# A change to a kernel

A Trainium2 kernel in Tile for eight cores. Each change is traced through the code before it is run; then its result is given, and at the end why.

## The inputs

From the reference program:

~~~python
D_MODEL = 1024
BATCH = 1
SEQ = 1024
DEPTH = 1
N_HEADS = 8
HEAD_DIM = 64
V_DIM = 2 * HEAD_DIM
ATTN_QK = N_HEADS * 2 * HEAD_DIM
ATTN_V = N_HEADS * V_DIM
Q_BLOCK = 128
POOL_WINDOWS = (2, 4, 8, 16)
N_POOL_GROUPS = len(POOL_WINDOWS)
POOL_GROUP_IN = 128
POOL_IN = N_POOL_GROUPS * POOL_GROUP_IN
POOL_GROUP_OUT = D_MODEL // N_POOL_GROUPS
N_BRANCHES = 2
IN_COLS = 2 * ATTN_QK + ATTN_V + POOL_IN + N_BRANCHES * D_MODEL
D_FF = -(-8 * D_MODEL // (3 * 256)) * 256
ALPHA = (2 * DEPTH) ** 0.25
BETA = (8 * DEPTH) ** -0.25
LN_EPS = 1e-5
RMS_EPS = 1e-5
N_MOD = 6
kernel_name = "hybrid_diffattn_multipool_deepnorm_block"
_first_inputs = setup_float32
_drawn_inputs = setup_float32
def setup_float32(seed: int = 0) -> dict:
    key = jax.random.key(0)
    ks = jax.random.split(key, 20)
    n = jax.random.normal
    f32 = jnp.float32
    L, D = DEPTH, D_MODEL
    return {
        "x": n(ks[0], (BATCH, SEQ, D), f32),
        "c": n(ks[1], (BATCH, D), f32),
        "w_ada": n(ks[2], (L, D, N_MOD * D), f32) * (0.5 * D ** -0.5),
        "b_ada": n(ks[3], (L, N_MOD * D), f32) * 0.01,
        "w_in": n(ks[4], (L, D, IN_COLS), f32) * D ** -0.5,
        "lambda_q1": n(ks[5], (L, HEAD_DIM), f32) * 0.1,
        "lambda_k1": n(ks[6], (L, HEAD_DIM), f32) * 0.1,
        "lambda_q2": n(ks[7], (L, HEAD_DIM), f32) * 0.1,
        "lambda_k2": n(ks[8], (L, HEAD_DIM), f32) * 0.1,
        "sub_g": 1.0 + 0.02 * n(ks[9], (L, V_DIM), f32),
        "w_pool": n(ks[10], (L, N_POOL_GROUPS, POOL_GROUP_IN, POOL_GROUP_OUT), f32) * POOL_GROUP_IN ** -0.5,
        "pool_scale": 1.0 + 0.1 * n(ks[11], (L, D), f32),
        "w_out": n(ks[12], (L, D, D), f32) * (BETA * D ** -0.5),
        "ln1_g": 1.0 + 0.02 * n(ks[13], (L, D), f32),
        "ln1_b": 0.02 * n(ks[14], (L, D), f32),
        "w_ffn_in": n(ks[15], (L, D, 2 * D_FF), f32) * D ** -0.5,
        "w_ffn_out": n(ks[16], (L, D_FF, D), f32) * (BETA * D_FF ** -0.5),
        "ln2_g": 1.0 + 0.02 * n(ks[17], (L, D), f32),
        "ln2_b": 0.02 * n(ks[18], (L, D), f32),
    }
def setup_float32(seed=0):
    import zlib
    import numpy as np
    out = dict(_first_inputs(seed))
    spreads = {}
    factors = {'b_ada': 8.0,
     'lambda_q1': 200.0,
     'lambda_k1': 8.0,
     'lambda_q2': 8.0,
     'lambda_k2': 8.0,
     'sub_g': 46.866,
     'pool_scale': 24.286,
     'ln1_g': 21.752,
     'ln1_b': 21.79,
     'ln2_g': 24.916,
     'ln2_b': 24.381,
     'w_ffn_in': 4.001,
     'w_ffn_out': 3.888}
    for name, (base, spread) in spreads.items():
        noise = np.random.default_rng([zlib.crc32(name.encode()), seed]).standard_normal(out[name].shape)
        drawn = base * np.exp(spread * noise) if base else spread * noise
        out[name] = __import__('jax').numpy.asarray(drawn.astype(out[name].dtype))
    for name, factor in factors.items():
        out[name] = (out[name] * factor).astype(out[name].dtype)
    return out
def setup_float32(seed=0):
    import zlib
    import numpy as np
    out = dict(_drawn_inputs(seed))
    spreads = {}
    factors = {'sub_g': 2.883, 'ln1_b': 2.696, 'ln2_g': 2.98, 'ln2_b': 2.963}
    for name, (base, spread) in spreads.items():
        noise = np.random.default_rng([zlib.crc32(name.encode()), seed]).standard_normal(out[name].shape)
        drawn = base * np.exp(spread * noise) if base else spread * noise
        out[name] = __import__('jax').numpy.asarray(drawn.astype(out[name].dtype))
    for name, factor in factors.items():
        out[name] = (out[name] * factor).astype(out[name].dtype)
    return out
def setup_inputs():
    return {k: jnp.asarray(v).astype(jnp.bfloat16) for k, v in setup_float32(0).items()}
~~~

## The kernel

This version passes the check below. Lines that stand in the diff are not repeated here, as marked.

~~~python
import numpy as np
import ml_dtypes
import concourse.bass as bass
import concourse.tile as tile
from concourse import mybir
F32 = mybir.dt.float32
BF = mybir.dt.bfloat16
AF = mybir.ActivationFunctionType
OP = mybir.AluOpType
AX = mybir.AxisListType
ALPHA = 2.0 ** 0.25
GROUPS = [list(range(8))]
DFF = 2816
def input_shard_spec():
    all8 = ("core_a", "core_b", "hbm")
    return {
        "c": (None, all8),
        "w_ada": (None, all8, None),
        "w_pool": (None, ("core_a", "core_b"), None, "hbm"),
        "pool_scale": (None, all8),
    }
def _tables():
    bf = ml_dtypes.bfloat16
    ident = np.eye(128, dtype=np.float32).astype(bf)
    qaug = np.zeros((8, 24, 1024), np.float32)
# ... lines 26 to 32 stand in the diff
        sl = 2.0 ** (-(c + 1))
        for i in range(8):
            cols = slice(128 * i, 128 * (i + 1))
            qaug[c, 3 * i, cols] = sl * loc
            qaug[c, 3 * i + 1, cols] = 1.0
            qaug[c, 3 * i + 2, cols] = 1.0
            for j in range(8):
                sg = float(np.sign(i - j))
                kc = slice(128 * j, 128 * (j + 1))
                kaug[c, 3 * i, kc] = -sg
                kaug[c, 3 * i + 1, kc] = -sl * 128 * abs(i - j)
                kaug[c, 3 * i + 2, kc] = sl * sg * loc
        diag[c] = -sl * np.abs(loc[:, None] - loc[None, :])
        half = (2, 4, 8, 16)[c // 2] // 2
        lo = np.clip(t - half, 0, 1024)
        hi = np.clip(t + half, 0, 1024)
# ... lines 49 to 70 stand in the diff
    KB = 1024
    from contextlib import ExitStack
    es = ExitStack()
    with es:
        P = es.enter_context(tc.tile_pool(name="P", bufs=1))
        big = es.enter_context(tc.tile_pool(name="big", bufs=2, space=bass.MemoryType.PSUM))
        sm = es.enter_context(tc.tile_pool(name="sm", bufs=4, space=bass.MemoryType.PSUM))
        D = es.enter_context(tc.tile_pool(name="D", bufs=1, space=bass.MemoryType.DRAM))
        es.enter_context(tc.manual_schedule(engines={E_.PE, E_.DVE, E_.Activation, E_.SP, E_.Pool}))
        def pbig():
            return big.tile([128, 1024], F32, name="pb", tag="pb")
        def psm(shape, dt=F32):
            return sm.tile(shape, dt, name="ps", tag="ps")
        blocks = [list(range(a, min(a + 4, 22))) for a in range(0, 22, 4)]
        w1 = [[P.tile([128, 8, 128 * len(b)], BF, name=f"w1_{j}_{g}") for g in range(2)] for j, b in enumerate(blocks)]
        ident = P.tile([128, 128], BF, name="ident")
        xo = P.tile([128, 1024], BF, name="xo")
        modc = P.tile([128, 48], F32, name="modc")
        g1b = P.tile([128, 1024], F32, name="g1b")
        rows = {n: P.tile([128, 1024], BF, name="row_" + n) for n in ("ln1_g", "ln1_b")}
        rv = P.tile([128, 8, 128], BF, name="rv")
        mhalf = P.tile([128, 8], F32, name="mhalf")
        moddr = D.tile([48, 128], F32, name="moddr")
        M_cm = tc.tile_pool(name="M", bufs=1)
        M = M_cm.__enter__()
        E_cm = tc.tile_pool(name="E", bufs=1, side="right")
        E = E_cm.__enter__()
        wada = E.tile([128, 6144], BF, name="wada", offset=0)
        hT = E.tile([128, 8, 1024], BF, name="hT", offset=16 * KB)
        win = [E.tile([128, 8, 128], BF, name=f"win{n}", offset=(32 + 2 * n) * KB) for n in range(3)]
        wug = E.tile([128, 8, 384], BF, name="wug", offset=38 * KB)
        xt = [E.tile([128, 1024], BF, name=f"x{t}", offset=(44 + 2 * t) * KB) for t in range(8)]
        xown = E.tile([128, 1024], BF, name="xown", offset=12 * KB)
        wo = E.tile([128, 8, 1024], BF, name="wo", offset=44 * KB)
        cc = M.tile([128, 1], BF, name="cc")
        bad = M.tile([48, 128], BF, name="bad")
        identf = M.tile([128, 128], F32, name="identf")
        qA = M.tile([128, 1024], BF, name="qA")
        qB = M.tile([128, 1024], BF, name="qB")
        kA = M.tile([128, 1024], BF, name="kA")
# ... lines 111 to 117 stand in the diff
        wps = M.tile([128, 128], BF, name="wps")
        psc = M.tile([128, 128], BF, name="psc")
        gsrc = M.tile([128, 18], F32, name="gsrc")
        gall = M.tile([128, 8, 18], F32, name="gall")
        gsrc2 = M.tile([128, 32], F32, name="gsrc2")
        gall2 = M.tile([128, 8, 32], F32, name="gall2")
        wadav = ins["w_ada"][0]
        S.dma_start(out=cc[:], in_=ins["c"][0].rearrange("(p o) -> p o", o=1))
        for h in range(2):
            SY.dma_start(out=wada[:, h * 1024:(h + 1) * 1024], in_=wadav[:, h * 1024:(h + 1) * 1024])
        pid = SY.partition_id()
# ... lines 129 to 145 stand in the diff
        S.activation(dum[:], gsrc[:, 0:1], AF.Tanh)
        dum2 = M.tile([128, 1], F32, name="dum2")
# ... lines 148 to 156 stand in the diff
        V.tensor_copy(cf[:], cc[:])
        S.activation(ct[:], cf[:], AF.Tanh, scale=0.5)
        V.scalar_tensor_tensor(ct[:], ct[:], 1.0, cf[:], OP.add, OP.mult)
        V.tensor_scalar(ca[:], ct[:], 0.5, None, OP.mult)
        pm = psm([128, 16])
        for j in range(16):
            T.matmul(pm[:, j:j + 1], wada[:, j * 128:(j + 1) * 128], ca[:], start=True, stop=True)
        st0 = M.tile([128, 2, 6], F32, name="st0")
# ... lines 165 to 174 stand in the diff
        T.transpose(pb_[:], bad[:], ident[0:48, 0:48])
        badT = M.tile([128, 48], F32, name="badT")
# ... lines 177 to 182 stand in the diff
        SY.dma_start(out=qA[64:88, :], in_=pidrow(d_qaug))
        SY.dma_start(out=qB[0:24, :], in_=pidrow(d_qaug))
        load_win(2)
        for h in range(2):
            SY.dma_start(out=wada[:, 2048 + h * 2048:4096 + h * 2048], in_=wadav[:, 2048 + h * 2048:4096 + h * 2048])
        SY.dma_start(out=diag[:], in_=pidrow(d_diag))
# ... lines 189 to 195 stand in the diff
        SY.dma_start(out=psc[:], in_=ins["pool_scale"][0].partition_broadcast(128))
        SY.dma_start(out=wp[:], in_=ins["w_pool"][0].rearrange("o c e -> (o c) e"))
        SY.dma_start(out=identf[:], in_=d_identf[:, :])
        xv = x.rearrange("(i s b) d -> i s b d", i=8, s=8)
        for i in range(8):
            SY.dma_start(out=xo[16 * i:16 * i + 16, :], in_=xv[i, ds(pid, 1), :, :].rearrange("o b d -> (o b) d"))
        wov = ins["w_out"][0].rearrange("(k p) n -> p k n", p=128)
        for k in range(0, 8, 2):
            SY.dma_start(out=wo[:, k:k + 2, :], in_=wov[:, k:k + 2, :])
        for n in rows:
            SY.dma_start(out=rows[n][:], in_=ins[n][0].partition_broadcast(128))
        w1v = ins["w_ffn_in"][0].rearrange("(k p) c -> p k c", p=128)
        def load_w1(j):
            a = blocks[j][0] * 128
            n = len(blocks[j]) * 128
            for g in range(2):
                for k in range(0, 8, 4):
# ... lines 213 to 222 stand in the diff
                for j in range(4):
                    T.transpose(pt[:, j * 128:(j + 1) * 128], xt[4 * h + j][:, k * 128:(k + 1) * 128], ident[:])
                dst = hT[:, k, h * 512:(h + 1) * 512]
                if k % 2 == 1:
                    S.activation(dst, pt[:], AF.Identity, bias=modc[:, k:k + 1], scale=modc[:, 8 + k:9 + k])
                else:
                    V.tensor_scalar(dst, pt[:], modc[:, 8 + k:9 + k], modc[:, k:k + 1], OP.mult, OP.add)
        def qk(n, h):
            a, b, sc = ((qA, qB, 0.125), (kA, kB, 1.0))[n]
            pq = psm([128, 512])
            for k in range(8):
                T.matmul(pq[:], win[n][:, k, :], hT[:, k, h * 512:(h + 1) * 512], start=(k == 0), stop=(k == 7))
            hs = slice(h * 512, (h + 1) * 512)
            S.activation(a[0:64, hs], pq[0:64, :], AF.Copy, scale=sc)
            V.tensor_scalar(b[64:128, hs], pq[64:128, :], sc, None, OP.mult)
        for t in range(4):
            norm(t)
        trans(0)
# ... lines 241 to 248 stand in the diff
        th = M.tile([128, 8, 256], BF, name="th")
        sgA = M.tile([128, 8, 128], BF, name="sgA")
        pgt = M.tile([128, 8, 128], BF, name="pgt")
        pTs = M.tile([128, 8, 128], BF, name="pTs")
        def vproj(h):
            pv = psm([128, 4, 128])
            for j in range(4):
                t = 4 * h + j
                for k in range(8):
                    T.matmul(pv[:, j, :], hT[:, k, t * 128:(t + 1) * 128], win[2][:, k, :], start=(k == 0), stop=(k == 7))
            if h == 0:
                S.activation(vv[:, 0:4, :], pv[:], AF.Copy)
            else:
                V.tensor_copy(vv[:, 4:8, :], pv[:])
        lp = M.tile([128, 2, 64], F32, name="lp")
        ls = M.tile([128, 2], F32, name="ls")
        nlam = M.tile([128, 1], F32, name="nlam")
        subh = M.tile([128, 128], BF, name="subh")
        def small_prep():
            V.tensor_tensor(lp[:, 0, :], lamv[:, 0, :], lamv[:, 1, :], OP.mult)
            V.tensor_tensor(lp[:, 1, :], lamv[:, 2, :], lamv[:, 3, :], OP.mult)
            V.tensor_reduce(ls[:], lp[:], AX.X, OP.add)
            S.activation(ls[:], ls[:], AF.Exp)
            V.tensor_tensor(nlam[:], ls[:, 1:2], ls[:, 0:1], OP.subtract)
            V.tensor_scalar(nlam[:], nlam[:], -0.2, None, OP.add)
            V.tensor_scalar(subh[:], subg[:], 0.4, None, OP.mult)
            V.tensor_tensor(wps[:], wp[:], psc[:], OP.mult)
        def mod_rest():
            pm2 = psm([128, 32])
            for j in range(32):
                T.matmul(pm2[:, j:j + 1], wada[:, (16 + j) * 128:(17 + j) * 128], ca[:], start=True, stop=True)
# ... lines 280 to 286 stand in the diff
            pr_ = psm([48, 128])
            T.matmul(pr_[:], modc[:], identf[:], start=True, stop=True)
            mrow = M.tile([48, 128], F32, name="mrow")
# ... lines 290 to 300 stand in the diff
        st = {}
        def qkmm(i, m):
            q_, k_ = ((qA, kA), (qB, kB))[m]
            qs = slice(i * 128, (i + 1) * 128)
            ps = pbig()
            for h in range(2):
                isd = (i // 4 == h)
                T.matmul(ps[:, h * 512:(h + 1) * 512], q_[:, qs], k_[:, h * 512:(h + 1) * 512], start=True, stop=not isd)
                if isd:
                    T.matmul(ps[:, qs], ident[:], diag[:], start=False, stop=True)
            st[i, "ps", m] = ps
        def smax(i, m):
            if m == 0:
                st[i, "nm"] = A.tile([128, 2], F32, name="nm", bufs=3)
                st[i, "sm"] = A.tile([128, 2], F32, name="sums", bufs=3)
            V.tensor_reduce(st[i, "nm"][:, m:m + 1], st[i, "ps", m][:], AX.X, OP.max, negate=True)
        def sexp(i, m):
            pe = A.tile([128, 1024], BF, name=f"p{m}")
            S.activation(pe[:], st[i, "ps", m][:], AF.Exp, bias=st[i, "nm"][:, m:m + 1], accum_out=st[i, "sm"][:, m:m + 1])
            st[i, "p", m] = pe
        def ugp(i):
            pu = psm([128, 384])
            for k in range(8):
                T.matmul(pu[:], hT[:, k, i * 128:(i + 1) * 128], wug[:, k, :], start=(k == 0), stop=(k == 7))
            st[i, "pu"] = pu
        def ugp_evac(i):
# ... lines 327 to 334 stand in the diff
            cf_ = A.tile([128, 1], F32, name="cf_")
            V.reciprocal(rr[:], s_[:, 1:2])
# ... lines 337 to 344 stand in the diff
        def atrans(i):
            pa = psm([128, 8, 128], BF)
            for j in range(8):
                T.transpose(pa[:, j, :], st[i, "p", 0][:, j * 128:(j + 1) * 128], ident[:])
            st[i, "pa"] = pa
            st[i, "aT"] = (A.tile([128, 4, 128], BF, name="aT0"), A.tile([128, 4, 128], BF, name="aT1"))
        def acopyA(i):
            S.activation(st[i, "aT"][1][:], st[i, "pa"][:, 4:8, :], AF.Copy)
        def acopyV(i):
            V.tensor_copy(st[i, "aT"][0][:], st[i, "pa"][:, 0:4, :])
        def av(i):
            po = psm([128, 128])
# ... lines 357 to 362 stand in the diff
            G.tensor_scalar(ss[:], ss[:], st[i, "es"][:], None, OP.add)
            G.tensor_tensor(ss[:], ss[:], mhalf[:, 0:1], OP.pow)
            st[i, "ss"] = ss
        def pool1(i):
            srcs = []
            if i > 0:
                srcs.append((i - 1, 0))
            srcs.append((i, 1 if i == 0 else (3 if i == 7 else 2)))
            if i < 7:
                srcs.append((i + 1, 4))
# ... lines 373 to 433 stand in the diff
        w2 = [E.tile([128, 1024], BF, name=f"w2_{b}", offset=2 * b * KB) for b in range(22)]
        w2v = ins["w_ffn_out"][0].rearrange("(k p) n -> p k n", p=128)
        for j, blk in enumerate(blocks):
            for b in blk:
# ... lines 438 to 493 stand in the diff
            blk = blocks[j]
            n = len(blk) * 128
            pgq = psm([128, 512])
# ... lines 497 to 505 stand in the diff
            V.scalar_tensor_tensor(tht[:, 0:n], tht[:, 0:n], 1.0, pgq[:, 0:n], OP.add, OP.mult)
            V.tensor_tensor(act[:, 0:n], tht[:, 0:n], puq[:, 0:n], OP.mult)
            acts[j] = act
        def ffn2(j, hh):
            for h in hh:
                hs = slice(h * 512, (h + 1) * 512)
                for bi, b in enumerate(blocks[j]):
                    T.matmul(py2[:, hs], acts[j][:, bi * 128:(bi + 1) * 128], w2[b][:, hs], start=(b == 0), stop=(b == 21))
        for j in range(len(blocks)):
            ffn1(j)
# ... lines 516 to 532 stand in the diff
            inc = cg.remote_dma_broadcast_einops(gath[:], ob[:], remote_sem=rg, repeat="R p f -> S p R f")
            cg.wait_inc(rg, inc, acquire=[gath[:]])
        ov = out[0].rearrange("(i s b) d -> i b s d", i=8, s=8)
        for i in range(8):
            (SY if i % 2 == 0 else S).dma_start(out=ov[i], in_=gath[16 * i:16 * i + 16, :, :])
        E_cm.__exit__(None, None, None)
~~~

## The check

Each version is built for the chip and then run in the instruction-level simulator with its race detector on. The run must end, and the outputs must be finite and agree with the reference within bounds. A version can fail by a data race, a semaphore race, a deadlock, NaN or inf, wrong values, a read of memory that it has not written, or a refusal by the build. The simulator fills memory that was never written with NaN and refuses most reads of bytes that still belong to an earlier tile. Tile gives a tile its slot at its first write; tiles of one tag take their slots in the order in which the code first writes them, while other ready work may be reordered; a deadlock over slots is found when the kernel is built. The race detector takes semaphore waits and drains, with what follows from them, as order. Queue order serves between TensorE's matmuls and transposes, except in the row-tile case below; on another engine it does not order a compute instruction's write after an earlier compute instruction's read, whatever the distance. It also counts as data races, when nothing orders them, two engines on one PSUM bank and 32-partition quadrant, reads included; two matmuls from different row tiles of one tiling mode into one bank and quadrant; and two Pool instructions in which different Q7 cores both read or both write the same 16 partitions, the cores being counted from each operand's start partition. A wait on an engine's compute instruction covers its earlier compute instructions. Most reads of SBUF or PSUM bytes last written under another tensor's name are refused, padding included.

## Change 1, to the kernel above

~~~diff
--- before.py
+++ after.py
@@ -26,7 +26,6 @@
     kaug = np.zeros((8, 24, 1024), np.float32)
     diag = np.zeros((8, 128, 128), np.float32)
     band = np.zeros((8, 128, 5 * 128), np.float32)
-    invc = np.zeros((8, 128, 8), np.float32)
     loc = np.arange(128)
     t = np.arange(1024)
     for c in range(8):
@@ -49,22 +48,21 @@
         cnt = (hi - lo).astype(np.float32)
         full = ((t[:, None] >= lo[None, :]) & (t[:, None] < hi[None, :])).astype(np.float32)
         full -= np.diag(cnt)
+        full *= 0.5 / cnt[None, :]
         for b, (j, i) in enumerate([(0, 1), (0, 0), (1, 1), (7, 7), (2, 1)]):
             band[c, :, b * 128:(b + 1) * 128] = full[j * 128:(j + 1) * 128, i * 128:(i + 1) * 128]
-        invc[c] = (1.0 / cnt).reshape(8, 128).T
-    return ident, qaug.astype(bf), kaug.astype(bf), diag.astype(bf), band.astype(bf), invc
+    return ident, qaug.astype(bf), kaug.astype(bf), diag.astype(bf), band.astype(bf)
 def kernel(tc, ins, outs):
     nc = tc.nc
     V, S, T, G, SY = nc.vector, nc.scalar, nc.tensor, nc.gpsimd, nc.sync
     ds = bass.ds
-    ident_np, qaug_np, kaug_np, diag_np, band_np, invc_np = _tables()
+    ident_np, qaug_np, kaug_np, diag_np, band_np = _tables()
     d_ident = nc.inline_tensor(ident_np, name="c_ident")
     d_identf = nc.inline_tensor(np.eye(128, dtype=np.float32), name="c_identf")
     d_qaug = nc.inline_tensor(qaug_np, name="c_qaug")
     d_kaug = nc.inline_tensor(kaug_np, name="c_kaug")
     d_diag = nc.inline_tensor(diag_np, name="c_diag")
     d_band = nc.inline_tensor(band_np, name="c_band")
-    d_invc = nc.inline_tensor(0.5 * invc_np, name="c_invc")
     out = outs[0]
     x = ins["x"][0]
     E_ = mybir.EngineType
@@ -111,7 +109,6 @@
         kB = M.tile([128, 1024], BF, name="kB")
         diag = M.tile([128, 128], BF, name="diag")
         band = M.tile([128, 640], BF, name="band")
-        invc = M.tile([128, 8], F32, name="invc")
         lamv = M.tile([128, 4, 64], BF, name="lamv")
         subg = M.tile([128, 128], BF, name="subg")
         wp = M.tile([128, 128], BF, name="wp")
@@ -129,17 +126,15 @@
         SY.dma_start(out=xown[:], in_=x[ds(pid * 128, 128), :])
         S.dma_start(out=ident[:], in_=d_ident[:, :])
         S.dma_start(out=bad[:], in_=ins["b_ada"][0].rearrange("(j p) -> j p", p=128))
-        for t in range(8):
+        for t in range(4):
             SY.dma_start(out=xt[t][:], in_=x[t * 128:(t + 1) * 128, :])
         win_v = ins["w_in"][0].rearrange("(k p) c -> p k c", p=128)
         offs = [pid * 128, pid * 128 + 1024, pid * 128 + 2048, (pid // 2) * 128 + 3072, pid * 128 + 3584, pid * 128 + 4608]
         def load_win(n):
             dst = win[n][:] if n < 3 else wug[:, :, (n - 3) * 128:(n - 2) * 128]
-            SY.dma_start(out=dst, in_=win_v[:, :, ds(offs[n], 128)])
+            return SY.dma_start(out=dst, in_=win_v[:, :, ds(offs[n], 128)])
         def pidrow(src):
             return src[ds(pid, 1), :, :].rearrange("o r c -> (o r) c")
-        load_win(1)
-        load_win(0)
         G.memset(mhalf[:], -0.5)
         V.memset(gsrc[:], 1.0)
         dum = M.tile([128, 1], F32, name="dum")
@@ -148,9 +143,12 @@
         G.tensor_tensor(dum2[:], gsrc[:, 0:1], mhalf[:, 0:1], OP.pow)
         for z in (kA, kB, qA, qB):
             V.memset(z[:], 0.0)
-        def rsqrt(o, i, n=1):
-            G.tensor_scalar(o, i, 1e-5, None, OP.add)
-            G.tensor_tensor(o, o, mhalf[:, 0:n], OP.pow)
+        def rsqrt(o, i, eps=1e-5):
+            G.tensor_scalar(o, i, eps, None, OP.add)
+            G.tensor_tensor(o, o, mhalf[:, 0:1], OP.pow)
+        def after(inst, dep):
+            tc.add_manual_dep(inst.ins, dep.ins.name, mybir.DependencyInfo(
+                mybir.DependencyClass.Sync, mybir.DependencyReason.DATA), reason="keep the DMA queue clear")
         cf = M.tile([128, 1], F32, name="cf")
         ct = M.tile([128, 1], F32, name="ct")
         ca = M.tile([128, 1], BF, name="ca")
@@ -165,10 +163,11 @@
         for h in range(2):
             V.bn_stats(st0[:, h, :], xown[:, h * 512:(h + 1) * 512])
         V.bn_aggr(gsrc[:, 16:18], st0[:].rearrange("p a b -> p (a b)"))
-        V.tensor_copy(gsrc[:, 0:16], pm[:])
-        colm_cm = tc.collective(replica_groups=GROUPS, shared_outs=[gall[:], gall2[:]], sems=2)
+        rsqrt(gsrc[:, 17:18], gsrc[:, 17:18])
+        gate = V.tensor_copy(gsrc[:, 0:16], pm[:])
+        colm_cm = tc.collective(replica_groups=GROUPS, shared_outs=[gall[:], gall2[:], rv[:]], sems=3)
         colm = colm_cm.__enter__()
-        rs1, rs2 = colm.sems
+        rs1, rs2, rs = colm.sems
         inc1 = colm.remote_dma_broadcast_einops(gall[:], gsrc[:], remote_sem=rs1, repeat="R p f -> S p R f")
         colm.wait_inc(rs1, inc1, acquire=[gall[:]])
         pb_ = psm([128, 48], BF)
@@ -177,6 +176,10 @@
         V.tensor_copy(badT[:], pb_[:])
         for n in (1, 4):
             V.tensor_scalar(badT[:, 8 * n:8 * n + 8], badT[:, 8 * n:8 * n + 8], 1.0, None, OP.add)
+        after(load_win(1), gate)
+        for t in range(4, 8):
+            SY.dma_start(out=xt[t][:], in_=x[t * 128:(t + 1) * 128, :])
+        load_win(0)
         for a, b in ((kA, kB), ):
             SY.dma_start(out=a[64:88, :], in_=pidrow(d_kaug))
             SY.dma_start(out=b[0:24, :], in_=pidrow(d_kaug))
@@ -189,7 +192,6 @@
         for n in range(3, 6):
             load_win(n)
         SY.dma_start(out=band[:], in_=pidrow(d_band))
-        SY.dma_start(out=invc[:], in_=pidrow(d_invc))
         for n, k in enumerate(("lambda_q1", "lambda_k1", "lambda_q2", "lambda_k2")):
             SY.dma_start(out=lamv[:, n, :], in_=ins[k][0].partition_broadcast(128))
         SY.dma_start(out=subg[:], in_=ins["sub_g"][0].partition_broadcast(128))
@@ -213,10 +215,8 @@
                     SY.dma_start(out=w1[j][g][:, k:k + 4, :], in_=w1v[:, k:k + 4, g * DFF + a:g * DFF + a + n])
         V.tensor_reduce(modc[:, 0:16], gall[:, :, 0:16].rearrange("p r j -> p j r"), AX.X, OP.add)
         V.tensor_tensor(modc[:, 0:16], modc[:, 0:16], badT[:, 0:16], OP.add)
-        rsx = M.tile([128, 8], F32, name="rsx")
-        rsqrt(rsx[:], gall[:, :, 17:18].rearrange("p r o -> p (r o)"), 8)
         def norm(t):
-            V.tensor_scalar(xt[t][:], xt[t][:], gall[:, t, 16:17], rsx[:, t:t + 1], OP.subtract, OP.mult)
+            V.tensor_scalar(xt[t][:], xt[t][:], gall[:, t, 16:17], gall[:, t, 17:18], OP.subtract, OP.mult)
         def trans(h):
             for k in range(8):
                 pt = psm([128, 512], BF)
@@ -241,8 +241,8 @@
         for t in range(4, 8):
             norm(t)
         qk(1, 0)
+        qk(0, 0)
         trans(1)
-        qk(0, 0)
         qk(1, 1)
         vv = M.tile([128, 8, 128], BF, name="vv")
         uu = M.tile([128, 8, 128], BF, name="uu")
@@ -280,7 +280,6 @@
             S.activation(gsrc2[:], pm2[:], AF.Copy)
             inc2 = colm.remote_dma_broadcast_einops(gall2[:], gsrc2[:], remote_sem=rs2, repeat="R p f -> S p R f")
             colm.wait_inc(rs2, inc2, acquire=[gall2[:]])
-            colm_cm.__exit__(None, None, None)
         def mod_rows():
             V.tensor_reduce(modc[:, 16:48], gall2[:].rearrange("p r j -> p j r"), AX.X, OP.add)
             V.tensor_tensor(modc[:, 16:48], modc[:, 16:48], badT[:, 16:48], OP.add)
@@ -290,11 +289,9 @@
             V.tensor_copy(mrow[:], pr_[:])
             SY.dma_start(out=moddr[:], in_=mrow[:])
             SY.dma_start(out=g1b[:], in_=modf[2048:3072].partition_broadcast(128))
+        def scale_g1():
+            G.tensor_scalar(g1b[:], g1b[:], 1.0 / ALPHA, None, OP.mult)
         modf = moddr[:].rearrange("r f -> (r f)")
-        vproj(0)
-        vproj(1)
-        mod_rest()
-        col = None
         A_cm = tc.tile_pool(name="A", bufs=2)
         A = A_cm.__enter__()
         RC = 128.0 ** -0.5
@@ -327,8 +324,8 @@
             pu = st[i, "pu"]
             S.activation(uu[:, i, :], pu[:, 0:128], AF.Copy)
             S.activation(th[:, i, :], pu[:, 128:384], AF.Tanh, scale=0.5)
-            G.tensor_scalar(th[:, i, :], th[:, i, :], 1.0, None, OP.add)
             G.tensor_tensor(sgA[:, i, :], th[:, i, 0:128], subh[:], OP.mult)
+            G.tensor_tensor(sgA[:, i, :], sgA[:, i, :], subh[:], OP.add)
         def comb(i):
             s_ = st[i, "sm"]
             rr = A.tile([128, 1], F32, name="rr")
@@ -337,8 +334,7 @@
             V.tensor_scalar(cf_[:], s_[:, 0:1], rr[:], nlam[:], OP.mult, OP.mult)
             p0, p1 = st[i, "p", 0], st[i, "p", 1]
             V.tensor_scalar(p1[:], p1[:], cf_[:], None, OP.mult)
-            G.tensor_tensor(p0[:, 768:1024], p0[:, 768:1024], p1[:, 768:1024], OP.add)
-            V.tensor_tensor(p0[:, 0:768], p0[:, 0:768], p1[:, 0:768], OP.add)
+            V.tensor_tensor(p0[:], p0[:], p1[:], OP.add)
             es_ = A.tile([128, 1], F32, name="es_")
             G.tensor_scalar(es_[:], s_[:, 0:1], s_[:, 0:1], 1e-5, OP.mult, OP.mult)
             st[i, "es"] = es_
@@ -357,6 +353,8 @@
             for j in range(8):
                 T.matmul(po[:], st[i, "aT"][j // 4][:, j % 4, :], vv[:, j, :], start=(j == 0), stop=(j == 7))
             st[i, "po"] = po
+        def rms(i):
+            po = st[i, "po"]
             sq = A.tile([128, 128], F32, name="sq")
             ss = A.tile([128, 1], F32, name="ss")
             S.activation(sq[:], po[:], AF.Square, scale=RC, accum_out=ss[:])
@@ -373,61 +371,83 @@
             pp = psm([128, 128])
             for n, (j, b) in enumerate(srcs):
                 T.matmul(pp[:], uu[:, j, :], band[:, b * 128:(b + 1) * 128], start=(n == 0), stop=(n == len(srcs) - 1))
-            S.activation(pTs[:, i, :], pp[:], AF.Copy)
+            st[i, "pp"] = pp
+        def pool1e(i):
+            S.activation(pTs[:, i, :], st[i, "pp"][:], AF.Copy)
         def pool2(i):
             p2 = psm([128, 128])
             T.matmul(p2[:], pTs[:, i, :], wps[:], start=True, stop=True)
-            V.scalar_tensor_tensor(pgt[:, i, :], p2[:], invc[:, i:i + 1], th[:, i, 128:256], OP.mult, OP.mult)
+            V.scalar_tensor_tensor(pgt[:, i, :], th[:, i, 128:256], 1.0, p2[:], OP.add, OP.mult)
         tot = [0]
         def mix(i):
             mx = A.tile([128, 128], BF, name="mx")
             mxb = A.tile([128, 128], BF, name="mxb")
             V.scalar_tensor_tensor(mx[:], st[i, "po"][:], st[i, "ss"][:], sgA[:, i, :], OP.mult, OP.mult)
             V.tensor_tensor(mxb[:], mx[:], pgt[:, i, :], OP.add)
-            tot[0] += cx.remote_dma_broadcast_einops(
+            tot[0] += colm.remote_dma_broadcast_einops(
                 rv[16 * i:16 * i + 16, :, :], mxb[:], remote_sem=rs, rearrange="R (S b) c -> S b R c")
-        cx_cm = tc.collective(replica_groups=GROUPS, shared_outs=[rv[:]], sems=1)
-        cx = cx_cm.__enter__()
-        (rs,) = cx.sems
         for i in range(10):
-            if i < 8:
+            new, c1, c2 = i < 8, 1 <= i < 9, 2 <= i
+            if new:
                 qkmm(i, 0)
                 smax(i, 0)
                 sexp(i, 0)
-            if 2 <= i:
+            if i == 0:
+                qkmm(i, 1)
+                smax(i, 1)
+                vproj(0)
+                vproj(1)
+            if c2:
+                av(i - 2)
+            if new:
+                ugp(i)
+                ugp_evac(i)
+            if c2:
+                rms(i - 2)
                 pool2(i - 2)
             if i == 0:
+                sexp(i, 1)
                 qk(0, 1)
                 small_prep()
-            if i < 8:
-                ugp(i)
-                ugp_evac(i)
-            if 1 <= i < 9:
+                mod_rest()
+            if c1:
                 comb(i - 1)
-            if i < 8:
+            if new and i:
                 qkmm(i, 1)
-            if 2 <= i:
-                mix(i - 2)
-            if i < 8:
                 smax(i, 1)
-                sexp(i, 1)
-            if 1 <= i < 9:
+            if c1:
                 atrans(i - 1)
+                pool1(i - 1)
                 acopyA(i - 1)
                 acopyV(i - 1)
-                pool1(i - 1)
-                av(i - 1)
+                pool1e(i - 1)
+            if new and i:
+                sexp(i, 1)
+            if c2:
+                mix(i - 2)
+            if i == 3:
+                scale_g1()
             if i == 1:
                 mod_rows()
                 for j in range(4):
                     load_w1(j)
-        cx.wait_inc(rs, tot[0], acquire=[rv[:]])
-        cx_cm.__exit__(None, None, None)
+        colm.wait_inc(rs, tot[0], acquire=[rv[:]])
+        colm_cm.__exit__(None, None, None)
         A_cm.__exit__(None, None, None)
         M_cm.__exit__(None, None, None)
         F = es.enter_context(tc.tile_pool(name="F", bufs=1, reuse_waits="tile"))
+        EPSA = 1e-5 / ALPHA ** 2
+        HS = [slice(0, 512), slice(512, 1024)]
+        pr = psm([128, 4, 128], BF)
+        pr2 = psm([128, 4, 128], BF)
+        for j in range(8):
+            T.transpose((pr, pr2)[j // 4][:, j % 4, :], rv[:, j, :], ident[:])
+        mT = F.tile([128, 4, 128], BF, name="mT")
+        mT2 = F.tile([128, 4, 128], BF, name="mT2")
+        gate = V.tensor_copy(mT[:], pr[:])
+        S.activation(mT2[:], pr2[:], AF.Copy)
         g2b = F.tile([128, 1024], F32, name="g2b")
-        SY.dma_start(out=g2b[:], in_=modf[5120:6144].partition_broadcast(128))
+        after(SY.dma_start(out=g2b[:], in_=modf[5120:6144].partition_broadcast(128)), gate)
         for n in ("ln2_g", "ln2_b"):
             rows[n] = F.tile([128, 1024], BF, name="row_" + n)
             SY.dma_start(out=rows[n][:], in_=ins[n][0].partition_broadcast(128))
@@ -438,56 +458,53 @@
                 SY.dma_start(out=w2[b][:], in_=w2v[:, b, :])
             if j + 4 < len(blocks):
                 load_w1(j + 4)
-        def ln_stats(pool, src, tag):
-            s6 = pool.tile([128, 2, 6], F32, name="st" + tag)
-            mv = pool.tile([128, 2], F32, name="mv" + tag)
-            rs_ = pool.tile([128, 1], F32, name="rs" + tag)
+        def residual_ln(name, ps, gb, res, g_, b_, dst):
+            t = F.tile([128, 1024], BF, name="t", tag="t")
+            s6 = F.tile([128, 2, 6], F32, name="st" + name)
+            mv = F.tile([128, 2], F32, name="mv" + name)
+            r = F.tile([128, 1], F32, name="r" + name)
             for h in range(2):
-                V.bn_stats(s6[:, h, :], src[:, h * 512:(h + 1) * 512])
+                src = ps(h)
+                V.tensor_tensor(t[:, HS[h]], src, gb[:, HS[h]], OP.mult)
+                V.tensor_tensor(t[:, HS[h]], t[:, HS[h]], res[:, HS[h]], OP.add)
+                V.bn_stats(s6[:, h, :], t[:, HS[h]])
             V.bn_aggr(mv[:], s6[:].rearrange("p a b -> p (a b)"))
-            rsqrt(rs_[:], mv[:, 1:2])
-            return mv, rs_
-        pr = psm([128, 4, 128], BF)
-        pr2 = psm([128, 4, 128], BF)
-        for j in range(8):
-            T.transpose((pr, pr2)[j // 4][:, j % 4, :], rv[:, j, :], ident[:])
-        mT = F.tile([128, 4, 128], BF, name="mT")
-        mT2 = F.tile([128, 4, 128], BF, name="mT2")
-        S.activation(mT[:], pr[:], AF.Copy)
-        V.tensor_copy(mT2[:], pr2[:])
-        z = F.tile([128, 1024], F32, name="z", tag="z")
-        s6 = F.tile([128, 2, 6], F32, name="stz")
-        mv = F.tile([128, 2], F32, name="mvz")
-        r_ = F.tile([128, 1], F32, name="rsz")
-        for h in range(2):
-            hs = slice(h * 512, (h + 1) * 512)
+            rsqrt(r[:], mv[:, 1:2], EPSA)
+            for h in range(2):
+                V.tensor_scalar(t[:, HS[h]], t[:, HS[h]], mv[:, 0:1], r[:], OP.subtract, OP.mult)
+            for h in range(2):
+                V.tensor_tensor(t[:, HS[h]], t[:, HS[h]], g_[:, HS[h]], OP.mult)
+            for h in range(2):
+                V.tensor_tensor(dst[:, HS[h]], t[:, HS[h]], b_[:, HS[h]], OP.add)
+        def wout(h):
             py = psm([128, 512])
             for k in range(8):
-                T.matmul(py[:], (mT, mT2)[k // 4][:, k % 4, :], wo[:, k, hs], start=(k == 0), stop=(k == 7))
-            V.tensor_tensor(z[:, hs], py[:], g1b[:, hs], OP.mult)
-            V.scalar_tensor_tensor(z[:, hs], xo[:, hs], ALPHA, z[:, hs], OP.mult, OP.add)
-            V.bn_stats(s6[:, h, :], z[:, hs])
+                T.matmul(py[:], (mT, mT2)[k // 4][:, k % 4, :], wo[:, k, HS[h]], start=(k == 0), stop=(k == 7))
+            return py[:]
+        x1 = F.tile([128, 1024], BF, name="x1")
+        residual_ln("z1", wout, g1b, xo, rows["ln1_g"], rows["ln1_b"], x1)
+        s6 = F.tile([128, 2, 6], F32, name="stx")
+        mv = F.tile([128, 2], F32, name="mvx")
+        r_ = F.tile([128, 1], F32, name="rx")
+        for h in range(2):
+            V.bn_stats(s6[:, h, :], x1[:, HS[h]])
         V.bn_aggr(mv[:], s6[:].rearrange("p a b -> p (a b)"))
         rsqrt(r_[:], mv[:, 1:2])
-        zb = F.tile([128, 1024], BF, name="zb")
-        x1 = F.tile([128, 1024], BF, name="x1")
-        V.tensor_scalar(zb[:], z[:], mv[:, 0:1], r_[:], OP.subtract, OP.mult)
-        V.tensor_tensor(zb[:], zb[:], rows["ln1_g"][:], OP.mult)
-        V.tensor_tensor(x1[:], zb[:], rows["ln1_b"][:], OP.add)
-        mv, r_ = ln_stats(F, x1, "x1")
         h2 = F.tile([128, 1024], BF, name="h2")
-        V.tensor_scalar(h2[:], x1[:], mv[:, 0:1], r_[:], OP.subtract, OP.mult)
-        ph = psm([128, 4, 128], BF)
-        ph2 = psm([128, 4, 128], BF)
+        ph = [psm([128, 4, 128], BF) for _ in range(2)]
         h2T = [F.tile([128, 4, 128], BF, name=f"h2T{n}") for n in range(2)]
+        for h in range(2):
+            V.tensor_scalar(h2[:, HS[h]], x1[:, HS[h]], mv[:, 0:1], r_[:], OP.subtract, OP.mult)
+            for k in range(4 * h, 4 * h + 4):
+                T.transpose(ph[h][:, k % 4, :], h2[:, k * 128:(k + 1) * 128], ident[:])
         for k in range(8):
-            T.transpose((ph, ph2)[k % 2][:, k // 2, :], h2[:, k * 128:(k + 1) * 128], ident[:])
-            if k % 2 == 0:
-                S.activation(h2T[0][:, k // 2, :], ph[:, k // 2, :], AF.Identity, bias=modc[:, 24 + k:25 + k], scale=modc[:, 32 + k:33 + k])
+            if k < 4:
+                S.activation(h2T[0][:, k, :], ph[0][:, k, :], AF.Identity, bias=modc[:, 24 + k:25 + k], scale=modc[:, 32 + k:33 + k])
             else:
-                V.tensor_scalar(h2T[1][:, k // 2, :], ph2[:, k // 2, :], modc[:, 32 + k:33 + k], modc[:, 24 + k:25 + k], OP.mult, OP.add)
+                V.tensor_scalar(h2T[1][:, k - 4, :], ph[1][:, k - 4, :], modc[:, 32 + k:33 + k], modc[:, 24 + k:25 + k], OP.mult, OP.add)
+        KO = (0, 4, 1, 5, 2, 6, 3, 7)
         FT = es.enter_context(tc.tile_pool(name="FT", bufs=2))
-        V.tensor_scalar(g2b[:], g2b[:], 0.5, None, OP.mult)
+        V.tensor_scalar(g2b[:], g2b[:], 0.5 / ALPHA, None, OP.mult)
         py2 = pbig()
         acts = {}
         def ffn1(j):
@@ -497,9 +514,9 @@
             puq = psm([128, 512])
             for g, dst in enumerate((pgq, puq)):
                 for bi in range(len(blk)):
-                    for k in range(8):
+                    for k in KO:
                         T.matmul(dst[:, bi * 128:(bi + 1) * 128], w1[j][g][:, k, bi * 128:(bi + 1) * 128],
-                                 h2T[k % 2][:, k // 2, :], start=(k == 0), stop=(k == 7))
+                                 h2T[k // 4][:, k % 4, :], start=(k == 0), stop=(k == 7))
             tht = FT.tile([128, 512], F32, name="tht")
             act = FT.tile([128, 512], BF, name="act")
             S.activation(tht[:, 0:n], pgq[:, 0:n], AF.Tanh, scale=0.5)
@@ -516,17 +533,8 @@
             if j:
                 ffn2(j - 1, (0, 1))
         ffn2(len(blocks) - 1, (0, 1))
-        z2 = F.tile([128, 1024], F32, name="z2", tag="z")
-        for h in range(2):
-            hs = slice(h * 512, (h + 1) * 512)
-            V.tensor_tensor(z2[:, hs], py2[:, hs], g2b[:, hs], OP.mult)
-            V.scalar_tensor_tensor(z2[:, hs], x1[:, hs], ALPHA, z2[:, hs], OP.mult, OP.add)
-        mv, r_ = ln_stats(F, z2, "z2")
         ob = F.tile([128, 1024], BF, name="ob")
-        zb2 = F.tile([128, 1024], BF, name="zb2")
-        V.tensor_scalar(zb2[:], z2[:], mv[:, 0:1], r_[:], OP.subtract, OP.mult)
-        V.tensor_tensor(zb2[:], zb2[:], rows["ln2_g"][:], OP.mult)
-        V.tensor_tensor(ob[:], zb2[:], rows["ln2_b"][:], OP.add)
+        residual_ln("z2", lambda h: py2[:, HS[h]], g2b, x1, rows["ln2_g"], rows["ln2_b"], ob)
         gath = E.tile([128, 8, 1024], BF, name="gath", offset=44 * KB)
         with tc.collective(replica_groups=GROUPS, shared_outs=[gath[:]], sems=1) as cg:
             (rg,) = cg.sems
~~~

### Trace

1. The hunks, in order.
 - `_tables`: `invc` goes, and the columns of `full` are scaled by `0.5 / cnt`, so `band` carries the factor. The tile `invc` and its DMA go.
 - Loads: `xt[0..3]` come first, then `load_win(1)` behind `gate`, then `xt[4..7]` and `load_win(0)`.
 - `rsqrt` takes an `eps`; `after` adds a manual dependency.
 - `gsrc[:, 17:18]` is turned into its reciprocal root before the broadcast. `colm` gains `rv` and a third semaphore. `rsx` goes and `norm` reads `gall[:, t, 17:18]`.
 - `qk(0, 0)` precedes `trans(1)`.
 - `mod_rest` no longer closes `colm`; `scale_g1` is new; `vproj` and `mod_rest` move into the loop.
 - `ugp_evac`, `comb`, `av`/`rms`, `pool1`/`pool1e`, `pool2` and `mix` are split or rewritten. The main loop is reordered, over tags `ps` (4 slots) and `pb` (2 slots).
 - Tail: `residual_ln`, `wout`, bf16 `t`, halves of `h2T` by `k // 4`, `KO`, gated `g2b`.

2. Table scaling. `full[s, t]` is indexed source by output, and `cnt[None, :]` scales output columns. The old `pgt` multiplied the row `t` of output by `0.5 / cnt`. In `pool1` the band is the moving operand, so its columns are the output tokens. The factor lands on the same index. `pgt` is now `(th + 1.0) * p2`, with `th` no longer raised in place; `p2` is the only PSUM tensor input on DVE, as the PSUM rule of the Trainium skill allows. This closes.

3. Statistics. `V.bn_aggr(gsrc[:, 16:18], ...)` writes mean and variance. `rsqrt(gsrc[:, 17:18], gsrc[:, 17:18])` then runs on Pool with `mhalf[:, 0:1]`, set by `G.memset(mhalf[:], -0.5)`. The broadcast of `gsrc` follows in the code. `norm` takes mean and root as two fp32 `[128, 1]` scalars from `gall`, one dtype. Closed by `colm.wait_inc(rs1, inc1, acquire=[gall[:]])`.

4. Does the gate stall anything? `gate = V.tensor_copy(gsrc[:, 0:16], pm[:])` needs the sixteen matmuls on `wada`, whose first two DMAs stand before the gated load on SP, and `ca`, made from `cc`, loaded on the Activation queue. `ident` and `bad` are also on that queue. Nothing before the gate needs an SP transfer issued after it, so no cycle exists.

5. Early projections. `qk(0, 0)` reads `hT` columns 0 to 511, written by `trans(0)`. `qk(1, 0)` and `qk(1, 1)` write all 1024 key columns. In trip 0, `qkmm(0, 0)` and `qkmm(0, 1)` read query columns 0 to 127, in half 0. Query half 1 comes from `qk(0, 1)` in trip 0 and is first read in trip 4. This closes.

6. Slots of `ps` in a middle trip, i = 3. The first writes are po(1) in `av`, pu(3) in `ugp`, p2(1), pa(2) in `atrans`, pp(2) in `pool1`. If pp(2) must take the slot of po(1), PE waits for `mix(1)` on DVE. DVE reaches it through `pgt`, `comb(2)`, `smax(3, 1)` and `acopyV(2)`. Those need p2, `qkmm(3, 1)` and pa(2), all issued on PE before pp(2). `ss` for `mix(1)` comes from `rms(1)` on Activation and two Pool operations, also earlier. No edge leads back to pp(2).

7. Slots in trip 0: two `pv`, pu(0), pq of `qk(0, 1)`, pm2. The fifth may need the first `pv`, which `S.activation(vv[:, 0:4, :], pv[:], AF.Copy)` frees without any later instruction. For `pb`, qkmm(0, 0) and qkmm(0, 1) take the two slots, and qkmm(1, 0) waits for `sexp(0, 0)`, already issued. No slot deadlock from the order alone.

8. Producers moved in trip 0. `small_prep` writes `lp`, `ls`, `nlam`, `subh` and `wps`. Who reads each first?
 - `nlam`: `comb(0)`, in trip 1, after it.
 - `wps`: `pool2(0)`, in trip 2, after it.
 - `subh`: `ugp_evac`, which has `G.tensor_tensor(sgA[:, i, :], th[:, i, 0:128], subh[:], OP.mult)` and the added `G.tensor_tensor(sgA[:, i, :], sgA[:, i, :], subh[:], OP.add)`.

9. Trip i = 0 by hand for `subh`. `new` is true, `c1` and `c2` are false. The calls are `qkmm(0, 0)`, `smax(0, 0)`, `sexp(0, 0)`, `qkmm(0, 1)`, `smax(0, 1)`, `vproj(0)`, `vproj(1)`, `ugp(0)`, `ugp_evac(0)`, then `sexp(0, 1)`, `qk(0, 1)`, `small_prep()`, `mod_rest()`. The Pool product with `subh` is therefore traced before `V.tensor_scalar(subh[:], subg[:], 0.4, None, OP.mult)`. In the old loop `small_prep()` stood in trip 0 ahead of `ugp(i)` and `ugp_evac(i)`.

10. Can something else write `subh` first? It is declared by `subh = M.tile([128, 128], BF, name="subh")`, which writes nothing. The DMA goes to `subg`, another tile. The printed body and the hunks give one writer, in `small_prep`, and one call of it. Could scheduling put the writer first? Dependencies follow the order in which accesses are traced: the earlier read makes the later write a write after read, so the writer waits for the reader. Slots are given at the first write, so at this read the tile does not even have a slot. The read meets bytes that `subh` never held, on every schedule.

11. Remaining loop items. `mod_rows` in trip 1 reads `gall2`, filled by `mod_rest` in trip 0. `modf` is bound before the loop. `scale_g1` in trip 3 follows the `g1b` DMA of trip 1, through the tracked tile. `mix` uses `rs` of `colm`, and `colm.wait_inc(rs, tot[0], acquire=[rv[:]])` precedes the exit, with `rs1`, `rs2` and `rs` separate.

12. Tail. Dividing the residual by `ALPHA` pairs `g1b / ALPHA`, `g2b * 0.5 / ALPHA` and `EPSA = 1e-5 / ALPHA ** 2`, so the normalised value is kept. `t` is reused for z2 after the reads for z1. `KO` starts with 0 and ends with 7, agreeing with `start=(k == 0), stop=(k == 7)`. `h2T[k // 4][:, k % 4, :]` matches the evacuation. The extra bf16 rounding of `t` cannot be weighed against the unseen bounds, but it comes after the fault.

13. Weighing. The single certain fault is the read of `subh` by `ugp_evac(0)` before `small_prep()` writes it. It is met while the first trip is built or run, ahead of any rounding effect in the tail. Were it to execute, NaN would follow in `sgA`, but the unwritten read itself comes first. The forecast is a failure by a read of memory never written.

Verdict before the run: it reads memory that it has not written, or goes out of bounds (chance of passing: 3 in 100).

### Result

The version read memory that it had not written, or went out of bounds.

~~~text
concourse.bass_interp.WorkerFailure: Worker process crashed during simulation: 1 (exit code 1), 2 (exit code 1), 3 (exit code 1), 4 (exit code 1), 5 (exit code 1), 6 (exit code 1), 7 (exit code 1), 8 (exit code 1)
Worker 1 raised RuntimeError: Attempt to read data for sbuf tensor subh_420 (id: 76) accessed memory that's uninitialized
(The other workers' errors are in this exception's `raised`, and on stderr.)
~~~

## Trying a fix

Steps 9 and 10 found it: the message's `subh_420` is the tile that the Pool product in `ugp_evac(0)` reads before `small_prep()` writes it. A repair must put that write first. Moving the one call also keeps `nlam` and `wps` ahead of their readers.

~~~diff
--- before.py
+++ after.py
@@ -398,4 +398,5 @@
                 vproj(0)
                 vproj(1)
+                small_prep()
             if c2:
                 av(i - 2)
@@ -409,5 +410,4 @@
                 sexp(i, 1)
                 qk(0, 1)
-                small_prep()
                 mod_rest()
             if c1:
~~~

`small_prep()` now precedes `ugp_evac(0)`, so the Pool read of `subh` waits for its DVE write. The call takes no `ps` or `pb` slot and needs only loads issued before the loop, so the slot counts stand and no cycle appears. The first fault may have hidden another: the longer life of `colm` with three semaphores, or the bf16 rounding of `t` against bounds that are not printed. Those two carry the remaining risk. Chance of passing: 87 in 100.

The patched version passed the check.

The pass confirms that the order of `small_prep()` and `ugp_evac(0)` was the fault, and that `colm` with three semaphores and the bf16 `t` pass too; the patched version was not run on a chip. The patch cures the fault and keeps the change. Moving the `subh` line alone would be another place to mend.

## Why change 1 failed

Tile derives dependencies from the traced order of accesses, so a read traced ahead of its only writer does not wait for that writer, and the later write waits for the read. The check's description adds that memory never written may as a rule not be read. Before the change, `small_prep()` preceded `ugp(i)` and `ugp_evac(i)` in trip 0.

A chip would be harmed too (not run): `sgA[:, 0, :]` would be built from whatever SBUF held there, both in the product and in the added `+ subh`, and `mix(0)` would send a part of the result to every core.

The trace in hindsight. The forecast was right, for the real cause. Steps 8 to 10 decided it, and they hold. Step 7's count of five `ps` tiles in trip 0 (two `pv`, pu, pq, pm2) agrees with the printed code. Step 10 spoke of "the printed body and the hunks", and the message confirms that no omitted line had written all the bytes of `subh` that were read. Step 12 left the bf16 `t` open against unseen bounds; the patched version keeps those tail lines, so the check accepts them. The slot orders of steps 6 and 7 are likewise kept, apart from the moved call, which takes no slot, and pass.

To carry over. When calls are reordered, in the first trip of an unrolled loop or elsewhere, list for each preparation helper every tile it writes, and check that the bytes of each are still written, by it or by another traced write, before their first traced read, including reads inside other helpers.
